# A change to a kernel

A Trainium2 kernel in raw Bass. Each change is traced through the code before it is run; then its result is given, and at the end why.

## The inputs

From the reference program:

~~~python
D_MODEL = 1024
BATCH = 1
SEQ = 2048
DEPTH = 1
D_MIX = D_MODEL
D_HYENA = D_MIX // 2
D_POOL = D_MIX - D_HYENA
HYENA_ORDER = 2
SHORT_CONV = 3
FILTER_EMB = 33
FILTER_HIDDEN = 64
FILTER_INNER = 2
DECAY_TARGET = 1e-2
FAST_DECAY_PCT = 0.3
SLOW_DECAY_PCT = 1.5
POOL_WINDOWS = (2, 4, 8, 16)
N_POOL_GROUPS = len(POOL_WINDOWS)
POOL_GROUP = D_POOL // N_POOL_GROUPS
D_HY_STREAMS = (HYENA_ORDER + 1) * D_HYENA
D_IN_PROJ = D_HY_STREAMS + D_HYENA + 2 * D_POOL
DEEPNORM_ALPHA = (2.0 * DEPTH) ** 0.25
DEEPNORM_BETA = (8.0 * DEPTH) ** -0.25
LN_EPS = 1e-5
kernel_name = "hybrid_hyena_pool_adaln_deepnorm_encoder"
_drawn_inputs = setup_inputs
def setup_inputs(seed: int = 0) -> dict:
    key = jax.random.key(seed)
    ks = jax.random.split(key, 21)
    f32 = jnp.float32
    def nrm(k, shape, scale):
        return jax.random.normal(k, shape, f32) * scale
    n = DEPTH
    return {
        "x": nrm(ks[0], (BATCH, SEQ, D_MODEL), 1.0),
        "c": nrm(ks[1], (BATCH, D_MODEL), 1.0),
        "w_ada": nrm(ks[2], (n, D_MODEL, 3 * D_MODEL), 0.5 * D_MODEL ** -0.5),
        "b_ada": nrm(ks[3], (n, 3 * D_MODEL), 0.02),
        "w_in": nrm(ks[4], (n, D_MODEL, D_IN_PROJ), D_MODEL ** -0.5),
        "b_in": nrm(ks[5], (n, D_IN_PROJ), 0.02),
        "conv_w": nrm(ks[6], (n, SHORT_CONV, D_HY_STREAMS), SHORT_CONV ** -0.5),
        "conv_b": nrm(ks[7], (n, D_HY_STREAMS), 0.02),
        "filt_w1": nrm(ks[8], (n, FILTER_EMB, FILTER_HIDDEN), FILTER_EMB ** -0.5),
        "filt_b1": nrm(ks[9], (n, FILTER_HIDDEN), 0.1),
        "filt_w_inner": nrm(ks[10], (n, FILTER_INNER, FILTER_HIDDEN, FILTER_HIDDEN), FILTER_HIDDEN ** -0.5),
        "filt_b_inner": nrm(ks[11], (n, FILTER_INNER, FILTER_HIDDEN), 0.1),
        "filt_w_out": nrm(ks[12], (n, FILTER_HIDDEN, HYENA_ORDER * 2 * D_HYENA),
                          FILTER_HIDDEN ** -0.5 * (SEQ / 8.0) ** -0.5),
        "filt_freq": 1.0 + nrm(ks[13], (n, FILTER_HIDDEN), 0.1),
        "hyena_bias": nrm(ks[14], (n, HYENA_ORDER, D_HYENA), 1.0),
        "pool_w": nrm(ks[15], (n, N_POOL_GROUPS, POOL_GROUP, POOL_GROUP), POOL_GROUP ** -0.5),
        "pool_scale": 1.0 + nrm(ks[16], (n, D_POOL), 0.1),
        "w_out": nrm(ks[17], (n, D_MIX, D_MODEL), D_MIX ** -0.5 * DEEPNORM_BETA),
        "b_out": nrm(ks[18], (n, D_MODEL), 0.02),
        "ln_g": 1.0 + nrm(ks[19], (n, D_MODEL), 0.05),
        "ln_b": nrm(ks[20], (n, D_MODEL), 0.02),
    }
def setup_inputs(seed=0):
    import zlib
    import numpy as np
    out = dict(_drawn_inputs(seed))
    spreads = {}
    factors = {'b_in': 3.832, 'pool_scale': 8.0, 'b_out': 8.0, 'ln_b': 2.95}
    for name, (base, spread) in spreads.items():
        noise = np.random.default_rng([zlib.crc32(name.encode()), seed]).standard_normal(out[name].shape)
        drawn = base * np.exp(spread * noise) if base else spread * noise
        out[name] = jnp.asarray(drawn.astype(out[name].dtype))
    for name, factor in factors.items():
        out[name] = (out[name] * factor).astype(out[name].dtype)
    return out
~~~

## The kernel

This version passes the check below. Parts that the changes do not touch are left out, as marked.

~~~python
from contextlib import ExitStack
import math
import numpy as np
import concourse.bass as bass
from concourse import mybir
F32 = mybir.dt.float32
F32R = mybir.dt.float32r
ALU = mybir.AluOpType
ACT = mybir.ActivationFunctionType
P = 128
D = 1024
L = 2048
DH = 512
NF = 2 * L
KT = D // P
PROJ = 3 * DH + DH + 2 * DH
EMB, HID = 33, 64
GS = L // P
GF = NF // P
NU = 16
CH = 512
# ... lines 22 to 24 left out
PAD = 8
# ... lines 26 to 29 left out
def _hilo(a, axis):
    hi = _round12(a)
    lo = _round12(np.asarray(a, np.float64) - hi)
    return np.ascontiguousarray(np.stack([hi, lo], axis=axis))
def shape_tables():
    tau = 2 * np.pi
    def row(slot, t1, t2):
        q = slot // 2
        ang = tau * ((q * (64 * t1 + t2)) % NF) / NF
        v = np.where(slot % 2 == 0, np.cos(ang), -np.sin(ang))
        return np.where(slot == 0, 1.0, np.where(slot == 1, 1.0 - 2.0 * (t1 % 2), v))
    p = np.arange(P)
    t1, j = p % 32, p // 32
    slot, jo = p // 2, p % 2
    g = np.arange(GS)[:, None, None]
# ... lines 45 to 51 stand in the diff
        back[:, :, jj, :] = (np.where(mine, parts[0], 0.0) * (2.0 / NF)).transpose(0, 2, 1)
    iw1 = _hilo(back, 3)
    n = np.arange(64)
    ang = tau * ((n[:, None] * n[None, :]) % 64) / 64
    c, s = np.cos(ang), np.sin(ang)
    gen = np.block([[c, -s], [s, c]])
    k = np.arange(32)
    a0 = tau * ((n[:, None] * k) % 64) / 64
    a32 = tau * ((n[:, None] * (32 + 64 * k)) % NF) / NF
    first = np.zeros((P, P))
    first[0:64, 0:32], first[0:64, 64:96] = np.cos(a0), -np.sin(a0)
    first[0:64, 64] = 1.0 - 2.0 * (n % 2)
    first[64:128, 32:64], first[64:128, 96:128] = np.cos(a32), -np.sin(a32)
    first_inv = first.T.copy()
    first_inv[0] *= 0.5
    first_inv[64] *= 0.5
    at_row = np.array([64 * i + 32 * (t2 // 16 % 2) + 16 * (t2 // 32) + t2 % 16 for i in range(2) for t2 in range(64)])
    side_by_side = np.array([2 * r + i for i in range(2) for r in range(64)])
    def of_filter(a):
        out = np.zeros_like(a)
        out[np.ix_(at_row, side_by_side)] = a
        return out
    def forward(mats):
        out = np.zeros((P, 2, P))
        for i in range(2):
            out[at_row, i, :] = mats[i]
        return out
    def backward(mats):
        out = np.zeros((P, 2, P))
        for i in range(2):
            out[:, i, at_row] = mats[i]
        return out
    f32 = np.float32
    t = np.linspace(0.0, 1.0, L, dtype=f32)[:, None]
    bands = (EMB - 1) // 2
    w = f32(2.0 * math.pi / L) * np.arange(L, dtype=f32)[:, None]
    f = np.linspace(1e-4, bands - 1, bands, dtype=f32)[None, :]
    fw = (f * w).astype(np.float64)
    z = np.concatenate([t, np.cos(fw), -np.sin(fw)], axis=-1).astype(f32)
    deltas = np.linspace(math.log(1e-2) / 1.5, math.log(1e-2) / 0.3, DH, dtype=f32)
# ... lines 92 to 99 stand in the diff
        for i in range(h):
            edge[gi, 0, i] = win / (i + h)
        for i in range(h - 1):
            edge[gi, 1, PAD - 1 - i] = win / (1 + i + h)
    return {
        "t_w1f": w1f, "t_w1s": w1s, "t_iw1": iw1,
        "t_kgen": _hilo(of_filter(gen), 1), "t_kfirst": _hilo(of_filter(first), 1),
        "t_fwd": _hilo(forward((first, gen)), 2), "t_inv": _hilo(backward((first_inv, gen.T)), 2),
        "t_z": np.ascontiguousarray(z2), "t_decay": np.ascontiguousarray(dec),
# ... lines 109 to 115 stand in the diff
    nc.tensor.matmul(out, w[0], m[1], start=False, stop=False, skip_group_check=True)
    return nc.tensor.matmul(out, w[1], m[0], start=False, stop=stop, skip_group_check=True)
def f32(ap):
    return ap.bitcast(F32)
def plain(eng, sem, value):
    eng.wait_ge(sem, value)
def after(eng, sem, count):
    if not (isinstance(count, int) and count <= 0):
        eng.wait_ge(sem, count)
U = 4
# ... lines 126 to 149 left out
class Scope:
    def __init__(self, nc, tag):
        self.nc, self.tag, self.ctx, self.semaphores = nc, tag, ExitStack(), []
# ... lines 153 to 159 left out
    def sb(self, name, shape, dt=F32):
        return self.ctx.enter_context(self.nc.sbuf_tensor(f"{self.tag}_{name}", shape, dt))
    def ps(self, name, shape):
        return self.ctx.enter_context(self.nc.psum_tensor(f"{self.tag}_{name}", shape, F32))
    def sem(self, name):
        self.semaphores.append(self.nc.alloc_semaphore(f"{self.tag}_{name}"))
        return self.semaphores[-1]
    def sems(self, name, n=2):
# ... lines 168 to 280 stand in the diff
                dve.wait_ge(w_in[k], 16)
                if k == 0:
                    dve.wait_ge(silu_done, 1)
                    nc.vector.tensor_scalar(acc[:, :], wa[:, 0, 0:2 * D], c_silu[:, 0:1], None,
                                            ALU.mult).then_inc(acc_done, 1)
                else:
                    dve.wait_ge(acc_done, k)
# ... lines 288 to 301 stand in the diff
                        nc.vector.scalar_tensor_tensor(out=arg[:, a, :], in0=turn[:, a, :], scalar=-c,
                                                       in1=arg[:, a, :], op0=ALU.mult, op1=ALU.add).then_inc(step, 1)
                        n += 1
# ... lines 305 to 332 stand in the diff
                    nc.scalar.activation(turn[:, a, :], arg[:, a, :], ACT.Copy, scale=1.0 / (2 * math.pi),
                                         bias=MAGIC).then_inc(turn_done[a], 1)
                    act.wait_ge(turn_done[a], 2 * layer + 1)
                    nc.scalar.activation(turn[:, a, :], turn[:, a, :], ACT.Copy, bias=-MAGIC).then_inc(turn_done[a], 1)
# ... lines 337 to 350 stand in the diff
            if 0 <= n - lag < units:
                step(n - lag)
def pair_rows(seq, u):
# ... lines 354 to 373 stand in the diff
        block = s.block()
# ... lines 375 to 445 stand in the diff
                dve.wait_ge(hi_done[r3], n // 3 + 1)
                if n >= 3:
                    dve.wait_ge(s1_done[(n - 3) % 2], (n - 3) // 2 + 1)
                nc.vector.tensor_tensor(klo[r3][:, :, :], kf[r3][:, :, :], f32(khi[r3][:, :, :]),
                                        ALU.subtract).then_inc(lo_done[r3], 1)
            staggered(N, (window, 0), (low, 1))
        @block.scalar
        def _(act):
            def high(n):
                r3 = n % 3
                act.wait_ge(k_done[r3], n // 3 + 1)
                if n >= 3:
                    act.wait_ge(s1_done[(n - 3) % 2], (n - 3) // 2 + 1)
                nc.scalar.activation(khi[r3][:, :, :], kf[r3][:, :, :], ACT.Copy).then_inc(hi_done[r3], 1)
            def evac(n):
                act.wait_ge(s1_done[n % 2], n // 2 + 1)
                after(act, stored[n % 4], 16 * (n // 4))
                nc.scalar.activation(xo[n % 4][:, :, :], s1_ps[n % 2][:, :, :], ACT.Copy).then_inc(evac_done[n % 2], 1)
            staggered(N, (high, 0), (evac, 3))
TILES = (0, 1, 2, 3, 16, 20, 17, 21, 18, 22, 19, 23, 4, 5, 6, 7, 8, 12, 9, 13, 10, 14, 11, 15)
# ... lines 466 to 473 left out
class Steps:
    def __init__(self, lo, hi, first, tables):
        self.lo, self.hi = lo, hi
        self.chunk, self.out, self.post, self.turn = ({g - first + lo: x for g, x in table.items()} for table in tables)
    def due(self, table, step, lag=0):
        return table.get(step - lag) if step < self.hi else None
def plan_steps(*stages):
    spans, at, first = [], [], 0
# ... lines 482 to 490 left out
    turn = {g + 1: q // 4 for g, q in post.items() if q % 4 == 3 and TILES[q // 4] < 8}
    assert len(post) == len(at) and max(post) < first
    return [Steps(*span, (chunk, out, post, turn)) for span in spans]
class Projection:
    def __init__(self, nc, t, s):
# ... lines 496 to 501 left out
        self.row = s.sb("row", [P, L + 2 * PAD])
        self.cv = s.sb("cv", [P, L])
        self.side = s.sb("side", [P, 2, CH])
# ... lines 505 to 511 left out
        self.w_in, self.consts, self.pad_set, self.eye_in = s.sem("w_in"), s.sem("consts"), s.sem("pad_set"), s.sem("eye_in")
        self.conv_step, self.row_used = s.sem("conv_step"), s.sem("row_used")
        self.whi_done, self.wlo_done, self.prj_done, self.bank_read = (
            s.sems(n) for n in ("whi_done", "wlo_done", "prj_done", "bank_read"))
    def load_consts(self, sp):
        t = self.t
        with self.nc.allow_non_contiguous_dma(reason="columns of small vectors"):
# ... lines 519 to 543 left out
    def half_chunk(self, pe, q, half):
        n, c, b, bank = q // 4, q % 4, q // 4 % 2, q % 2
# ... lines 546 to 549 left out
        cols = slice(c * CH, (c + 1) * CH)
        for k in range(4 * half, 4 * half + 4):
            mm = mm3(self.nc, self.pp[bank][:, :], (self.whi[b][:, k, :], self.wlo[b][:, k, :]),
# ... lines 553 to 559 left out
    def to_row(self, act, q):
# ... lines 561 to 565 left out
        self.nc.scalar.activation(self.row[:, PAD + c * CH:PAD + (c + 1) * CH], self.pp[q % 2][:, :], ACT.Identity,
                                  bias=self.b_in[:, col:col + 1]).then_inc(self.bank_read[q % 2], 1)
# ... lines 568 to 573 left out
    def conv(self, dve, q):
# ... lines 575 to 577 left out
        rows = [self.row[:, PAD - 1 + i + c * CH:PAD - 1 + i + (c + 1) * CH] for i in range(3)]
# ... lines 579 to 588 left out
class Turned:
    def __init__(self, nc, s, pj, px, first, base):
        self.nc, self.pj, self.first, self.base = nc, pj, first, base
        self.st = [pj.side[:, b, :].rearrange("p (g c) -> p g c", g=4) for b in range(2)]
        self.px = px
        self.tr_done, self.tr_read, self.st_stored = (s.sems(n) for n in ("tr_done", "tr_read", "st_stored"))
# ... lines 595 to 599 left out
    def turn(self, pe, n, part):
        i = n - self.first
        j, use = part % 2, 2 * i + part // 2
# ... lines 603 to 606 left out
        src = self.pj.cv[:, :].rearrange("p (q g) -> p g q", g=GS)
# ... lines 608 to 611 left out
        j, use = part % 2, 2 * (n - self.first) + part // 2
# ... lines 613 to 615 left out
    def store(self, sp, vx, n, part):
        i = n - self.first
        j, use = part % 2, 2 * i + part // 2
        sp.wait_ge(self.tr_read[j], use + 1)
        col = P * (self.base + i)
        sp.dma_start(vx[:, 4 * part:4 * part + 4, col:col + P], self.st[j][:, :, :]).then_inc(self.st_stored[j], 16)
# ... lines 622 to 625 left out
    def __init__(self, nc, s, pj, first, base):
        self.nc, self.pj, self.first, self.base = nc, pj, first, base
        self.sg = pj.side
        self.gated = s.sems("gated")
        self.stored = s.sems("stored_c", 4)
# ... lines 631 to 650 left out
        cols = slice(c * CH, (c + 1) * CH)
        self.nc.vector.tensor_tensor(self.pj.cv[:, cols], self.pj.cv[:, cols], self.sg[:, c % 2, :],
                                     ALU.mult).then_inc(self.gated[c % 2], 1)
    def store(self, sp, dst, q):
        c = q % 4
        sp.wait_ge(self.gated[c % 2], 2 * self.pair(q) + c // 2 + 1)
        cols = slice(c * CH, (c + 1) * CH)
        sp.dma_start(dst[self.base + self.pair(q), :, cols], self.pj.cv[:, cols]).then_inc(self.stored[c], 16)
# ... lines 659 to 671 left out
    def __init__(self, nc, s, pj, first, base):
        super().__init__(nc, s, pj, first, base)
        self.lv = s.sb("lv", [P, 2, CH + 2 * PAD])
        self.p = s.sb("pooled", [P, CH])
        self.phl = s.sb("phl", [P, 2, CH], F32R)
        self.pw = s.sb("pw", [P, 4, P])
        self.pwhl = s.sb("pwhl", [P, 2, 4, P], F32R)
        self.px = [s.ps(f"px{b}", [P, CH]) for b in range(2)]
        self.pw_in, self.pwhi_done, self.pwlo_done, self.pool_step, self.phi_done, self.plo_done, self.mix_done, self.mixed = (
            s.sem(n) for n in ("pw_in", "pwhi_done", "pwlo_done", "pool_step", "phi_done", "plo_done", "mix_done", "mixed"))
    def index(self, q):
        return 4 * self.pair(q) + q % 4
    def load(self, sp):
        src = self.pj.t["pool_w"][0, :, :, :].rearrange("g c d -> c g d")
        sp.dma_start(self.pw[:, :, :], src).then_inc(self.pw_in, 16)
# ... lines 687 to 703 left out
        row, step = self.pj.row, self.steps(q)
        self.pj.row_ready(dve, q)
        src, at0, n, k = row, PAD + c * CH - h, 1, 0
# ... lines 707 to 770 left out
        ps = [s.ps(f"ps{b}", [P, 2, CH]) for b in range(2)]
        tabs_in, copied, hi_done, lo_done = s.sem("tabs_in"), s.sem("copied"), s.sem("hi_done"), s.sem("lo_done")
        xt_in, u_done, uhi_done, ulo_done = (s.sems(n, 4) for n in ("xt_in", "u_done", "uhi_done", "ulo_done"))
        a_in, stored, mm_done, even_out, odd_out = (
            s.sems(n) for n in ("a_in", "stored", "mm_done", "even_out", "odd_out"))
        block = s.block()
        N = 2 * NU
# ... lines 778 to 793 left out
            def store(n):
                sp.wait_ge(even_out[n % 2], n // 2 + 1)
                sp.wait_ge(odd_out[n % 2], n // 2 + 1)
                sp.dma_start(pair_rows(kfreq[n // NU], n % NU), out[n % 2][:, :, :]).then_inc(stored[n % 2], 16)
# ... lines 798 to 995 left out
        tab = [s.sb(f"tab{b}", [P, 2, P], F32R) for b in range(3)]
        xo = [s.sb(f"xo{b}", [P, 2, DH]) for b in range(3)]
        ps = [s.ps(f"ps{b}", [P, 2, CH]) for b in range(2)]
        z_in, tab_in, stored = (s.sems(n, 3) for n in ("z_in", "tab_in", "stored"))
# ... lines 1000 to 1007 left out
            def load(n):
                if n >= 3:
                    sp.wait_ge(lo_done[(n - 3) % 2], (n - 3) // 2 + 1)
                    sp.wait_ge(mm_done[(n - 3) % 2], (n - 3) // 2 + 1)
                sp.dma_start(z[n % 3][:, :], vx_rows(vx, n)[:, :, 0:DH]).then_inc(z_in[n % 3], 16)
                sp.dma_start(f32(tab[n % 3][:, :, :]), tabs["w1s"][n, :, :, :]).then_inc(tab_in[n % 3], 16)
            def store(n):
                sp.wait_ge(out0[n % 2], n // 2 + 1)
                sp.wait_ge(out1[n % 2], n // 2 + 1)
                sp.dma_start(group_rows(xseq, n), xo[n % 3][:, :, :]).then_inc(stored[n % 3], 16)
# ... lines 1018 to 1105 left out
def spectrum_product(nc, tag, tabs, t, pj, xseq, kfreq, bseq, gt, g2, plan, vx=None):
# ... lines 1107 to 1124 left out
        ahi_done, alo_done, u_done, swap_done, straight_done, turn_done, y_done, yhi_done, ylo_done, b_done, out_done, stored = (
            s.sem(n) for n in ("ahi_done", "alo_done", "u_done", "swap_done", "straight_done", "turn_done", "y_done",
                               "yhi_done", "ylo_done", "b_done", "out_done", "stored"))
# ... lines 1128 to 1147 left out
            def store(n):
                sp.wait_ge(out_done, n + 1)
                sp.dma_start(pair_rows(bseq, n), out[:, :, :]).then_inc(stored, 16)
# ... lines 1151 to 1338 left out
        xo = [s.sb(f"xo{b}", [P, 2, DH]) for b in range(2)]
# ... lines 1340 to 1342 left out
        x_in, x1_in, itab_in, ftab_in, inv_done, z_done, zhi_done, zlo_done, fwd_done, out0, out1, stored = (
            s.sems(n) for n in ("x_in", "x1_in", "itab_in", "ftab_in", "inv_done", "z_done", "zhi_done", "zlo_done",
                                "fwd_done", "out0", "out1", "stored"))
# ... lines 1346 to 1358 left out
            def store(n):
                r, used = n % 2, n // 2
                sp.wait_ge(out0[r], used + 1)
                sp.wait_ge(out1[r], used + 1)
                sp.dma_start(group_rows(xseq, n), xo[r][:, :, :]).then_inc(stored[r], 16)
# ... lines 1364 to 1494 left out
        tab = [s.sb(f"tab{b}", [P, 2, 2, P], F32R) for b in range(4)]
        wf = [s.sb(f"wf{b}", [P, D]) for b in range(2)]
        gate = s.sb("gate", [P, D])
# ... lines 1498 to 1501 left out
        eye_in, gate_in, ya_in, bias_in = (s.sem(n) for n in ("eye_in", "gate_in", "ya_in", "bias_in"))
        z_done, tr_done = s.sems("z_done"), s.sems("tr_done")
        x_in, tab_in = s.sems("x_in", 4), s.sems("tab_in", 4)
        hi_done, lo_done, mm_done, y_done, w_in, w_scaled, whi_done, wlo_done = (
            s.sems(n) for n in ("hi_done", "lo_done", "mm_done", "y_done", "w_in", "w_scaled", "whi_done", "wlo_done"))
# ... lines 1507 to 1510 left out
            def load(n):
                if n >= 4:
                    sp.wait_ge(lo_done[n % 2], (n - 4) // 2 + 1)
                    sp.wait_ge(mm_done[n % 2], (n - 4) // 2 + 1)
                sp.dma_start(x[n % 4][:, :, :], group_rows(bseq, n)).then_inc(x_in[n % 4], 16)
                sp.dma_start(f32(tab[n % 4][:, :, :, :]), tabs["iw1"][n, :, :, :, :]).then_inc(tab_in[n % 4], 16)
# ... lines 1517 to 1601 left out
def output_norm(nc, t, ya, yp, whl, gate_bias, out):
    with Scope(nc, "out") as s:
# ... lines 1604 to 1615 left out
        ps = [s.ps(f"ps{b}", [P, 2, CH]) for b in range(2)]
        consts, eps_set = s.sem("consts"), s.sem("eps_set")
        yb_in = s.sems("yb_in", 4)
        x_in, hi_done, lo_done, mm_done, step, skip_done, sum_done, var_done, root_done, scaled, o_done, stored = (
# ... lines 1620 to 1623 left out
        def _(sp):
            def load_yb(c):
                cols = slice(c * CH, (c + 1) * CH)
                sp.dma_start(yb[:, :, cols], yp[:, :, cols].rearrange("k p t -> p k t")).then_inc(yb_in[c], 16)
            def load(it, b):
                r, used = at(it, b, 2)
                after(sp, skip_done[r], used)
                row = P * (U * it + b)
                src = t["x"][0, row:row + P, :] if isinstance(it, int) else t["x"][0, bass.ds(row, P), :]
                sp.dma_start(x[r][:, :], src).then_inc(x_in[r], 16)
                if isinstance(it, int) and U * it + b == 1:
                    sp.dma_start(ln_g[:, :], t["ln_g"][0, :].partition_broadcast(P)).then_inc(consts, 16)
                    sp.dma_start(ln_b[:, :], t["ln_b"][0, :].partition_broadcast(P)).then_inc(consts, 16)
                    for c in range(1, 4):
                        load_yb(c)
            def store(it, b):
                r, used = at(it, b, 2)
                sp.wait_ge(o_done[r], used + 1)
                row = P * (U * it + b)
                dst = out[0, row:row + P, :] if isinstance(it, int) else out[0, bass.ds(row, P), :]
                sp.dma_start(dst, o[r][:, :]).then_inc(stored[r], 16)
# ... lines 1645 to 1649 left out
        def _(pe):
            def unit(it, b):
                r, used = at(it, b, 2)
                after(pe, sum_done[r], used)
                for part in range(2):
                    pe.wait_ge(lo_done[r], 2 * used + part + 1)
                    for h in range(2):
                        cols = slice(h * CH, (h + 1) * CH)
                        for k in range(4 * part, 4 * part + 4):
                            mm = mm3(nc, ps[r][:, h, :], (yhi[r][:, k, :], ylo[r][:, k, :]),
# ... lines 1660 to 1663 left out
        def _(act):
            def high(it, b):
                r, used = at(it, b, 2)
                cols = bass.ds(P * (U * it + b), P)
# ... lines 1668 to 1684 left out
        def _(dve):
            def low(it, b):
                r, used = at(it, b, 2)
                cols = bass.ds(P * (U * it + b), P)
                dve.wait_ge(hi_done[r], 2 * used + 1)
                after(dve, mm_done[r], used)
                nc.vector.tensor_tensor(ylo[r][:, 0:4, :], ya[:, :, cols],
                                        f32(yhi[r][:, 0:4, :]), ALU.subtract).then_inc(lo_done[r], 1)
                dve.wait_ge(hi_done[r], 2 * used + 2)
                nc.vector.tensor_tensor(ylo[r][:, 4:8, :], yb[:, :, cols],
                                        f32(yhi[r][:, 4:8, :]), ALU.subtract).then_inc(lo_done[r], 1)
            def skip(it, b):
# ... lines 1697 to 1699 left out
                nc.vector.scalar_tensor_tensor(out=res[r][:, :], in0=x[r][:, :], scalar=ALPHA, in1=gate_bias[:, :],
                                               op0=ALU.mult, op1=ALU.add).then_inc(skip_done[r], 1)
            def norm(it, b):
# ... lines 1703 to 1712 left out
                nc.vector.tensor_tensor(res[r][:, :], ps[r][:, :, :].rearrange("p a b -> p (a b)"), res[r][:, :],
                                        ALU.add).then_inc(sum_done[r], 1)
                dve.wait_ge(sum_done[r], used + 1)
# ... lines 1716 to 1723 left out
                nc.vector.scalar_tensor_tensor(out=res[r][:, :], in0=res[r][:, :], scalar=mv[r][:, 0:1], in1=ln_g[:, :],
                                               op0=ALU.subtract, op1=ALU.mult).then_inc(scaled[r], 1)
# ... lines 1726 to 1734 left out
                nc.vector.scalar_tensor_tensor(out=o[r][:, :], in0=res[r][:, :], scalar=sm[r][:, 3:4], in1=ln_b[:, :],
                                               op0=ALU.mult, op1=ALU.add).then_inc(o_done[r], 1)
            pipeline(dve, GS, [(low, 0), (skip, 0), (norm, 1)])
def encoder_layer(nc, t, out):
    def scratch(name, shape):
        return nc.dram_tensor(name, shape, F32, kind="Internal").ap()
    kseq = scratch("kseq", [2, NF, DH])
# ... lines 1742 to 1745 left out
    g2 = scratch("g2", [4, P, L])
    yp = scratch("yp", [4, P, L])
    rows = scratch("rows", [2, D])
    tabs = {n: t["t_" + n] for n in ("w1f", "kgen", "kfirst", "fwd", "inv")}
    for n in ("w1s", "iw1"):
        tabs[n] = scratch("own_" + n, list(t["t_" + n].shape))
# ... lines 1752 to 1761 stand in the diff
            vf, sig, sp1, btw, sp2 = plan_steps(
                (-5, 33, range(-4, 33)),
                (-1, 17, [-1, 0, 1, 2, 4, 5, 6, 8, 9, 10, 12, 14, 16]),
                (-1, 18, range(-1, 18)),
# ... lines 1766 to 1774 left out
        with (nc.sbuf_tensor("ya", [P, 4, L], F32, side="right") as ya,
              nc.sbuf_tensor("gate_bias", [P, D], F32, side="right") as gate_bias,
              nc.sbuf_tensor("whl", [P, 2, KT, D], F32R, side="right") as whl):
            last_inverse(nc, t, tabs, bseq[1], rows, g2, ya, gate_bias, whl)
            output_norm(nc, t, ya, yp, whl, gate_bias, out)
_INS = ["x", "c", "w_ada", "b_ada", "w_in", "b_in", "conv_w", "conv_b", "filt_w1", "filt_b1", "filt_w_inner",
        "filt_b_inner", "filt_w_out", "filt_freq", "hyena_bias", "pool_w", "pool_scale", "w_out", "b_out",
        "ln_g", "ln_b"]
def kernel(**inputs):
# ... lines 1784 to 1789 left out
    given = {name: _np.ascontiguousarray(inputs[name]) for name in _INS}
# ... lines 1791 to 1797 left out
~~~

## The check

Each version is built for the chip and then run in the instruction-level simulator with its race detector on. The run must end, and the outputs must be finite and agree with the reference within bounds. A version can fail by a data race, a semaphore race, a deadlock, NaN or inf, wrong values, a read of memory that it has not written, or a refusal by the build. The simulator fills memory that was never written with NaN and refuses most reads of bytes that still belong to an earlier tile.

## Change 1, to the kernel above

~~~diff
--- before.py
+++ after.py
@@ -45,7 +45,9 @@
     same = (j[:, None] % 2) == jo[None, :]
     parts = [row(slot[None, None, :], t1[None, :, None] + 32 * h, 16 * j[None, :, None] + g) * same for h in range(2)]
     w1s = _hilo(parts[0], 2)
-    w1f = _hilo(np.stack(parts, 2), 3)
+    turned = parts[1][:, ::-1, :]
+    first_half = np.arange(GS)[:, None, None] < GS // 2
+    w1f = _hilo(np.stack([np.where(first_half, parts[0], turned), np.where(first_half, turned, parts[0])], 2), 3)
     back = np.zeros((GS, P, 2, P))
     for jj in range(2):
         mine = same & ((j // 2) == jj)[:, None]
@@ -92,8 +94,10 @@
     dec = np.exp((-t * np.abs(deltas)[None, :]).astype(np.float64)).astype(f32)
     def grouped(a):
         return a.reshape(32, 4, GS, -1).transpose(2, 1, 0, 3).reshape(GS, P, -1)
-    z2 = np.concatenate([grouped(z).reshape(L, EMB).T, grouped(z[::-1]).reshape(L, EMB).T], 0)
-    dec = np.stack([grouped(dec), grouped(dec[::-1])], 2)
+    def both_ways(a):
+        return a[:GS // 2], a[GS // 2:][::-1]
+    z2 = np.concatenate([a.reshape(L // 2, EMB).T for a in both_ways(grouped(z))], 0)
+    dec = np.stack(both_ways(grouped(dec)), 2)
     edge = np.ones((4, 2, PAD))
     for gi, win in enumerate(WINDOWS):
         h = win // 2
@@ -109,7 +113,16 @@
         "t_edge": np.ascontiguousarray(edge, f32), "t_eye": np.eye(P, dtype=f32),
     }
 def laid_out(given):
-    return {"t_xt": np.ascontiguousarray(given["x"][0].T),
+    wl = np.zeros((P, 3, P), np.float32)
+    for half in range(2):
+        rows, cols = slice(EMB * half, EMB * half + EMB), slice(HID * half, HID * half + HID)
+        wl[rows, 0, cols] = given["filt_w1"][0]
+        wl[cols, 1:3, cols] = given["filt_w_inner"][0].transpose(1, 0, 2)
+    net = np.stack([given["filt_b1"][0], *given["filt_b_inner"][0], given["filt_freq"][0]], 1)
+    cols = np.concatenate([np.concatenate([net, net], 0), given["c"][0].reshape(KT, P).T,
+                           given["b_ada"][0, 0:2 * D].reshape(2 * KT, P).T], 1)
+    return {"t_wl": wl, "t_cols": np.ascontiguousarray(cols),
+            "t_xt": np.ascontiguousarray(given["x"][0].T),
             "t_win": np.ascontiguousarray(given["w_in"][0].reshape(KT, P, PROJ // P, P).transpose(2, 1, 0, 3))}
 def mm3(nc, out, w, m, start, stop):
     nc.tensor.matmul(out, w[0], m[0], start=start, stop=False, skip_group_check=True)
@@ -168,113 +181,117 @@
         return [self.sem(f"{name}{i}") for i in range(n)]
     def block(self):
         return self.ctx.enter_context(self.nc.Block())
-def front(nc, t, hfil, wfil, tabs, scale1, shift, rows):
+class Filters:
+    def __init__(self, nc, s):
+        self.hfil = s.sb("hfil", [P, 2, GS // 2, P], F32R)
+        self.wfil = [s.sb(f"wfil{x}", [P, 2, 2, DH], F32R) for x in range(2)]
+        self.dec = s.sb("dec", [P, GS // 2, 2, DH])
+        self.tab = [s.sb(f"tab{b}", [P, 2, 2, P], F32R) for b in range(3)]
+        self.gate = s.sb("gate", [1, 2, D])
+        self.bias = s.sb("bias", [1, 2, DH])
+        self.e0 = s.sb("e0", [1, P])
+        self.dec_in, self.tab_in = s.sems("dec_in", GS // 2), s.sems("tab_in", 3)
+        self.rows_out, self.bias_in, self.e0_set, self.crossed = (
+            s.sem(n) for n in ("rows_out", "bias_in", "e0_set", "crossed"))
+    def group(self, m):
+        return GS - 1 - m // 2 if m % 2 else m // 2
+    def load_tab(self, pool, tabs, m):
+        pool.dma_start(self.tab[m % 3][:, :, :, :], tabs["w1f"][self.group(m), :, :, :, :]).then_inc(self.tab_in[m % 3], 16)
+def front(nc, t, fl, tabs, scale1, shift, rows):
     MAGIC = 1.5 * 2.0 ** 23
     C1 = 6.28125
     C2 = 2 * math.pi - C1
     PI = 3.1415925
-    HL = L // 2
     with Scope(nc, "net") as s:
-        feat = s.sb("feat", [P, L])
+        feat = s.sb("feat", [P, L // 2])
         wl = s.sb("wl", [P, 3, P])
-        cols = s.sb("cols", [P, 4])
-        arg = s.sb("arg", [P, 2, HL])
-        turn = s.sb("turn", [P, 2, HL])
-        h = s.sb("h", [P, 2, HL])
+        cols = s.sb("cols", [P, 28])
+        arg = s.sb("arg", [P, 2, CH])
+        turn = s.sb("turn", [P, 2, CH])
+        h = s.sb("h", [P, 2, CH])
         wa = s.sb("wa", [P, KT, 3 * D])
         acc = s.sb("acc", [P, 2 * D])
         wraw = s.sb("wraw", [P, 2, DH])
-        c_in = s.sb("c_in", [P, KT])
         c_silu = s.sb("c_silu", [P, KT])
-        b_cols = s.sb("b_cols", [P, 16])
         b_gate = s.sb("b_gate", [1, D])
         b_out = s.sb("b_out", [1, D])
-        gate = s.sb("gate", [1, 2, D])
         ones = s.sb("ones", [P, 1])
-        ps = s.ps("ps", [P, 4, CH])
+        ps = s.ps("ps", [P, 2, CH])
         ps_cols = s.ps("ps_cols", [P, 16])
         ps_gate = s.ps("ps_gate", [P, 2, CH])
-        zeroed, loaded, step, split_hi, split_lo = (
-            s.sem(n) for n in ("zeroed", "loaded", "step", "split_hi", "split_lo"))
+        ones_set, cols_in, net_in, step, split_hi, split_lo = (
+            s.sem(n) for n in ("ones_set", "cols_in", "net_in", "step", "split_hi", "split_lo"))
         lin_done, arg_done, turn_done, fold_done, sin_done = (
             s.sems(n) for n in ("lin_done", "arg_done", "turn_done", "fold_done", "sin_done"))
-        w_in, g_in = s.sems("w_in", KT), s.sems("g_in")
+        w_in, g_in = s.sems("w_in", KT), s.sems("g_in", KT)
         wraw_in, whi_done, wlo_done = (s.sem(n) for n in ("wraw_in", "whi_done", "wlo_done"))
-        c_loaded, b_loaded, silu_done, acc_done, sum_done, cols_done, gate_done, prod_done, rows_out = (
-            s.sem(n) for n in ("c_loaded", "b_loaded", "silu_done", "acc_done", "sum_done", "cols_done",
-                               "gate_done", "prod_done", "rows_out"))
+        b_loaded, silu_done, acc_done, vec_done, gate_summed, cols_done, gate_done, prod_done = (
+            s.sem(n) for n in ("b_loaded", "silu_done", "acc_done", "vec_done", "gate_summed", "cols_done",
+                               "gate_done", "prod_done"))
         block = s.block()
-        psf = ps[:, :, :].rearrange("p (a c) b -> p a (c b)", a=2)
         @block.sync
         def _(sp):
-            sp.dma_start(feat[0:2 * EMB, :], t["t_z"][:, :]).then_inc(loaded, 16)
-            with nc.allow_non_contiguous_dma(reason="columns of small vectors"):
-                for half in range(2):
-                    hs = slice(64 * half, 64 * half + 64)
-                    for c, src in ((0, t["filt_b1"]), (3, t["filt_freq"])):
-                        sp.dma_start(cols[hs, c:c + 1], src.rearrange("o p -> p o")).then_inc(loaded, 16)
-                    sp.dma_start(cols[hs, 1:3], t["filt_b_inner"][0, :, :].rearrange("i p -> p i")).then_inc(loaded, 16)
-            sp.wait_ge(zeroed, 1)
-            for half in range(2):
-                hs = slice(64 * half, 64 * half + 64)
-                sp.dma_start(wl[EMB * half:EMB * half + EMB, 0, hs], t["filt_w1"][0, :, :]).then_inc(loaded, 16)
-                sp.dma_start(wl[hs, 1:3, hs], t["filt_w_inner"][0, :, :, :].rearrange("i a b -> a i b")).then_inc(loaded, 16)
-            for k in range(KT):
+            sp.dma_start(wl[:, :, :], t["t_wl"][:, :, :]).then_inc(net_in, 16)
+            sp.dma_start(feat[0:2 * EMB, :], t["t_z"][:, :]).then_inc(net_in, 16)
+            for k in range(4):
                 sp.dma_start(wa[:, k, 0:2 * D], t["w_ada"][0, k * P:(k + 1) * P, 0:2 * D]).then_inc(w_in[k], 16)
             osrc = t["filt_w_out"][0, :, :].rearrange("f (o r d) -> f o r d", o=2, r=2)
             for r in range(2):
                 sp.dma_start(wraw[64 * r:64 * r + 64, :, :], osrc[:, :, r, :]).then_inc(wraw_in, 16)
-            wsrc = t["w_ada"][0, :, :].rearrange("(k p) n -> p k n", p=P)
-            for q in range(2):
-                cols_q = slice(2 * D + q * CH, 2 * D + (q + 1) * CH)
-                sp.dma_start(wa[:, :, cols_q], wsrc[:, :, cols_q]).then_inc(g_in[q], 16)
-            with nc.allow_non_contiguous_dma(reason="columns of small vectors"):
-                sp.dma_start(b_cols[:, :], t["b_ada"][0, 0:2 * D].rearrange("(k p) -> p k", p=P)).then_inc(b_loaded, 16)
+            for k in range(4, KT):
+                sp.dma_start(wa[:, k, 0:2 * D], t["w_ada"][0, k * P:(k + 1) * P, 0:2 * D]).then_inc(w_in[k], 16)
             sp.dma_start(b_gate[:, :], t["b_ada"][:, 2 * D:3 * D]).then_inc(b_loaded, 16)
             sp.dma_start(b_out[:, :], t["b_out"]).then_inc(b_loaded, 16)
+            sp.dma_start(fl.bias[0:1, :, :], t["hyena_bias"][0:1, :, :]).then_inc(fl.bias_in, 16)
+            for k in range(KT):
+                sp.dma_start(wa[:, k, 2 * D:3 * D], t["w_ada"][0, k * P:(k + 1) * P, 2 * D:3 * D]).then_inc(g_in[k], 16)
+                if k == 3:
+                    sp.dma_start(fl.dec[:, 0, :, :], t["t_decay"][0, :, :, :]).then_inc(fl.dec_in[0], 16)
+            for half in range(2):
+                sp.wait_ge(whi_done, 1)
+                sp.wait_ge(wlo_done, 1)
+                sp.dma_start(f32(fl.wfil[1][64 - 64 * half:128 - 64 * half, :, :, :]),
+                             f32(fl.wfil[0][64 * half:64 * half + 64, :, :, :])).then_inc(fl.crossed, 16)
+            for i in range(1, GS // 2):
+                sp.dma_start(fl.dec[:, i, :, :], t["t_decay"][i, :, :, :]).then_inc(fl.dec_in[i], 16)
             sp.wait_ge(prod_done, 1)
             sp.wait_ge(gate_done, 1)
-            sp.dma_start(rows, gate[:, :, :]).then_inc(rows_out, 16)
-            sp.wait_ge(rows_out, 16)
+            sp.dma_start(rows, fl.gate[:, :, :]).then_inc(fl.rows_out, 16)
         @block.gpsimd
         def _(pool):
-            nc.gpsimd.memset(wl[:, :, :], 0.0).then_inc(zeroed, 1)
-            pool.wait_ge(zeroed, 1)
-            nc.gpsimd.memset(ones[:, :], 1.0).then_inc(zeroed, 1)
-            pool.wait_ge(whi_done, 1)
-            nc.gpsimd.tensor_tensor(wfil[:, 1, :, :], wraw[:, :, :], f32(wfil[:, 0, :, :]),
-                                    ALU.subtract).then_inc(wlo_done, 1)
-            pool.wait_ge(wlo_done, 1)
+            for m in range(3):
+                fl.load_tab(pool, tabs, m)
+            nc.gpsimd.memset(ones[:, :], 1.0).then_inc(ones_set, 1)
+            nc.gpsimd.memset(fl.e0[:, :], 0.0).then_inc(fl.e0_set, 1)
+            pool.wait_ge(fl.e0_set, 1)
+            nc.gpsimd.memset(fl.e0[:, 0:1], 1.0).then_inc(fl.e0_set, 1)
         @block.tensor
         def _(pe):
             def layer_product(layer):
-                src, k = (feat, 2 * EMB) if layer == 0 else (h[:, :, :].rearrange("p a b -> p (a b)"), P)
+                src, k = (feat[:, :].rearrange("p (a c) -> p a c", a=2), 2 * EMB) if layer == 0 else (h, P)
                 for a in range(2):
                     if layer:
                         pe.wait_ge(sin_done[a], layer)
-                    for c in range(2 * a, 2 * a + 2):
-                        mm = nc.tensor.matmul(ps[:, c, :], wl[0:k, layer, :], src[0:k, c * CH:(c + 1) * CH],
-                                              start=True, stop=True)
-                    mm.then_inc(lin_done[a], 1)
-            def gate_product(q):
-                pe.wait_ge(g_in[q], 16)
-                for k in range(KT):
-                    mm = nc.tensor.matmul(ps_gate[0:1, q, :], c_silu[:, k:k + 1],
-                                          wa[:, k, 2 * D + q * CH:2 * D + (q + 1) * CH], start=k == 0, stop=k == KT - 1)
-                mm.then_inc(sum_done, 1)
-            pe.wait_ge(loaded, 11 * 16)
+                    nc.tensor.matmul(ps[:, a, :], wl[0:k, layer, :], src[0:k, a, :], start=True,
+                                     stop=True).then_inc(lin_done[a], 1)
+            pe.wait_ge(net_in, 32)
             layer_product(0)
             layer_product(1)
             layer_product(2)
             pe.wait_ge(silu_done, 1)
-            gate_product(0)
-            gate_product(1)
-            pe.wait_ge(zeroed, 2)
+            for k in range(KT):
+                pe.wait_ge(g_in[k], 16)
+                for q in range(2):
+                    mm = nc.tensor.matmul(ps_gate[0:1, q, :], c_silu[:, k:k + 1],
+                                          wa[:, k, 2 * D + q * CH:2 * D + (q + 1) * CH], start=k == 0, stop=k == KT - 1,
+                                          skip_group_check=True)
+            mm.then_inc(gate_summed, 1)
+            pe.wait_ge(ones_set, 1)
             pe.wait_ge(acc_done, KT)
             for j in range(16):
                 mm = nc.tensor.matmul(ps_cols[:, j:j + 1], acc[:, j * P:(j + 1) * P], ones[:, :], start=True, stop=True,
                                       skip_group_check=True)
-            mm.then_inc(sum_done, 1)
+            mm.then_inc(vec_done, 1)
         @block.vector
         def _(dve):
             def weigh(k):
@@ -288,14 +305,14 @@
                     nc.vector.scalar_tensor_tensor(out=acc[:, :], in0=wa[:, k, 0:2 * D], scalar=c_silu[:, k:k + 1],
                                                    in1=acc[:, :], op0=ALU.mult, op1=ALU.add).then_inc(acc_done, 1)
             n = 0
+            dve.wait_ge(cols_in, 16)
             for layer in range(3):
                 for a in range(2):
                     dve.wait_ge(lin_done[a], layer + 1)
                     if layer:
                         dve.wait_ge(sin_done[a], layer)
-                    nc.vector.tensor_scalar(arg[:, a, :], psf[:, a, :], cols[:, layer:layer + 1], cols[:, 3:4],
+                    nc.vector.tensor_scalar(arg[:, a, :], ps[:, a, :], cols[:, layer:layer + 1], cols[:, 3:4],
                                             ALU.add, ALU.mult).then_inc(arg_done[a], 1)
-                weigh(3 * layer)
                 for a in range(2):
                     dve.wait_ge(turn_done[a], 2 * layer + 2)
                     for c in (C1, C2):
@@ -305,28 +322,32 @@
                         dve.wait_ge(step, n)
                     nc.vector.tensor_scalar(arg[:, a, :], arg[:, a, :], PI, -PI, ALU.min,
                                             ALU.max).then_inc(fold_done[a], 1)
-                for k in range(3 * layer + 1, min(3 * layer + 3, KT)):
-                    weigh(k)
+                weigh(layer)
             for a in range(2):
-                gs = slice(8 * a, 8 * a + 8)
+                gs = slice(4 * a, 4 * a + 4)
                 dve.wait_ge(split_hi, a + 1)
-                nc.vector.tensor_tensor(hfil[:, 1, gs, :], h[:, a, :].rearrange("p (g c) -> p g c", c=P),
-                                        f32(hfil[:, 0, gs, :]), ALU.subtract).then_inc(split_lo, 1)
-            dve.wait_ge(b_loaded, 48)
-            dve.wait_ge(sum_done, 3)
-            nc.vector.tensor_tensor(shift[:, :], ps_cols[:, 0:8], b_cols[:, 0:8], ALU.add).then_inc(cols_done, 1)
-            nc.vector.scalar_tensor_tensor(out=scale1[:, :], in0=ps_cols[:, 8:16], scalar=1.0, in1=b_cols[:, 8:16],
+                nc.vector.tensor_tensor(fl.hfil[:, 1, gs, :], h[:, a, :].rearrange("p (g c) -> p g c", c=P),
+                                        f32(fl.hfil[:, 0, gs, :]), ALU.subtract).then_inc(split_lo, 1)
+            dve.wait_ge(whi_done, 1)
+            nc.vector.tensor_tensor(fl.wfil[0][:, 1, :, :], wraw[:, :, :], f32(fl.wfil[0][:, 0, :, :]),
+                                    ALU.subtract).then_inc(wlo_done, 1)
+            for k in range(3, KT):
+                weigh(k)
+            dve.wait_ge(b_loaded, 32)
+            dve.wait_ge(gate_summed, 1)
+            nc.vector.tensor_tensor(fl.gate[:, 0, :], ps_gate[0:1, :, :].rearrange("p a b -> p (a b)"), b_gate[:, :],
+                                    ALU.add).then_inc(gate_done, 1)
+            dve.wait_ge(vec_done, 1)
+            nc.vector.tensor_tensor(shift[:, :], ps_cols[:, 0:8], cols[:, 12:20], ALU.add).then_inc(cols_done, 1)
+            nc.vector.scalar_tensor_tensor(out=scale1[:, :], in0=ps_cols[:, 8:16], scalar=1.0, in1=cols[:, 20:28],
                                            op0=ALU.add, op1=ALU.add).then_inc(cols_done, 1)
-            nc.vector.tensor_tensor(gate[:, 0, :], ps_gate[0:1, :, :].rearrange("p a b -> p (a b)"), b_gate[:, :],
-                                    ALU.add).then_inc(gate_done, 1)
             dve.wait_ge(gate_done, 1)
-            nc.vector.tensor_tensor(gate[:, 1, :], b_out[:, :], gate[:, 0, :], ALU.mult).then_inc(prod_done, 1)
+            nc.vector.tensor_tensor(fl.gate[:, 1, :], b_out[:, :], fl.gate[:, 0, :], ALU.mult).then_inc(prod_done, 1)
         @block.scalar
         def _(act):
-            with nc.allow_non_contiguous_dma(reason="columns of small vectors"):
-                act.dma_start(c_in[:, :], t["c"].rearrange("o (k p) -> p (o k)", p=P)).then_inc(c_loaded, 16)
-            act.wait_ge(c_loaded, 16)
-            nc.scalar.activation(c_silu[:, :], c_in[:, :], ACT.Silu).then_inc(silu_done, 1)
+            act.dma_start(cols[:, :], t["t_cols"][:, :]).then_inc(cols_in, 16)
+            act.wait_ge(cols_in, 16)
+            nc.scalar.activation(c_silu[:, :], cols[:, 4:12], ACT.Silu).then_inc(silu_done, 1)
             for layer in range(3):
                 for a in range(2):
                     act.wait_ge(arg_done[a], layer + 1)
@@ -337,14 +358,13 @@
                 for a in range(2):
                     act.wait_ge(fold_done[a], layer + 1)
                     nc.scalar.activation(h[:, a, :], arg[:, a, :], ACT.Sin).then_inc(sin_done[a], 1)
-                if layer == 1:
-                    act.wait_ge(wraw_in, 32)
-                    nc.scalar.activation(wfil[:, 0, :, :], wraw[:, :, :], ACT.Copy).then_inc(whi_done, 1)
             for a in range(2):
-                gs = slice(8 * a, 8 * a + 8)
+                gs = slice(4 * a, 4 * a + 4)
                 act.wait_ge(sin_done[a], 3)
-                nc.scalar.activation(hfil[:, 0, gs, :], h[:, a, :].rearrange("p (g c) -> p g c", c=P),
+                nc.scalar.activation(fl.hfil[:, 0, gs, :], h[:, a, :].rearrange("p (g c) -> p g c", c=P),
                                      ACT.Copy).then_inc(split_hi, 1)
+            act.wait_ge(wraw_in, 32)
+            nc.scalar.activation(fl.wfil[0][:, 0, :, :], wraw[:, :, :], ACT.Copy).then_inc(whi_done, 1)
 def staggered(units, *steps):
     for n in range(units + max(lag for _, lag in steps)):
         for step, lag in steps:
@@ -354,20 +374,14 @@
     return seq[256 * u:256 * u + 256, :].rearrange("(i p) c -> p i c", i=2)
 def group_rows(seq, g):
     return seq.rearrange("(p m g) c -> p g m c", m=2, g=GS)[:, g, :, :]
-def filter_stage1(nc, t, tabs, hfil, wfil, kseq):
+def filter_stage1(nc, t, tabs, fl, kseq):
     with Scope(nc, "fs1") as s:
-        e0 = s.sb("e0", [1, P])
-        bias = s.sb("bias", [1, 2, DH])
-        tab = [s.sb(f"tab{b}", [P, 2, 2, P], F32R) for b in range(3)]
-        dec = [s.sb(f"dec{b}", [P, 2, DH]) for b in range(3)]
         kf = [s.sb(f"k{b}", [P, 2, DH]) for b in range(3)]
         khi = [s.sb(f"khi{b}", [P, 2, DH], F32R) for b in range(3)]
         klo = [s.sb(f"klo{b}", [P, 2, DH], F32R) for b in range(3)]
         xo = [s.sb(f"xo{b}", [P, 2, DH]) for b in range(4)]
         gen_ps = [s.ps(f"gen{b}", [P, 2, CH]) for b in range(2)]
         s1_ps = [s.ps(f"s1{b}", [P, 2, CH]) for b in range(2)]
-        loaded, e0_set = s.sem("loaded"), s.sem("e0_set")
-        dec_in, tab_in = s.sems("dec_in", 3), s.sems("tab_in", 3)
         k_done, hi_done, lo_done = (s.sems(n, 3) for n in ("k_done", "hi_done", "lo_done"))
         gen_done, s1_done, evac_done = (s.sems(n) for n in ("gen_done", "s1_done", "evac_done"))
         stored = s.sems("stored", 4)
@@ -375,71 +389,62 @@
         N = 2 * GS
         @block.sync
         def _(sp):
-            sp.dma_start(bias[0:1, :, :], t["hyena_bias"][0:1, :, :]).then_inc(loaded, 16)
-            def load(n):
-                g = n // 2
-                if n % 2 == 0:
-                    if g >= 3:
-                        last = 2 * (g - 3) + 1
-                        sp.wait_ge(k_done[last % 3], last // 3 + 1)
-                    sp.dma_start(dec[g % 3][:, :, :], t["t_decay"][g, :, :, :]).then_inc(dec_in[g % 3], 16)
-            def store(n):
+            for n in range(N):
                 sp.wait_ge(evac_done[n % 2], n // 2 + 1)
-                sp.dma_start(group_rows(kseq[n % 2], n // 2), xo[n % 4][:, :, :]).then_inc(stored[n % 4], 16)
-            for n in range(4):
-                load(n)
-            staggered(N, (store, 4), (lambda n: load(n + 4) if n + 4 < N else None, 1))
+                sp.dma_start(group_rows(kseq[n % 2], fl.group(n // 2)), xo[n % 4][:, :, :]).then_inc(stored[n % 4], 16)
             for b in range(4):
                 sp.wait_ge(stored[b], 16 * N // 4)
+            sp.wait_ge(fl.rows_out, 16)
         @block.gpsimd
         def _(pool):
-            nc.gpsimd.memset(e0[:, :], 0.0).then_inc(e0_set, 1)
-            pool.wait_ge(e0_set, 1)
-            nc.gpsimd.memset(e0[:, 0:1], 1.0).then_inc(e0_set, 1)
-            for g in range(GS):
-                if g >= 3:
-                    last = 2 * (g - 3) + 1
-                    pool.wait_ge(s1_done[last % 2], last // 2 + 1)
-                pool.dma_start(tab[g % 3][:, :, :, :], tabs["w1f"][g, :, :, :, :]).then_inc(tab_in[g % 3], 16)
+            for m in range(3, GS):
+                last = 2 * (m - 3) + 1
+                pool.wait_ge(s1_done[last % 2], last // 2 + 1)
+                fl.load_tab(pool, tabs, m)
         @block.tensor
         def _(pe):
             def gen(n):
-                r, g, o = n % 2, n // 2, n % 2
+                r, m, o = n % 2, n // 2, n % 2
+                i, x = m // 2, m % 2
                 if n >= 2:
                     pe.wait_ge(k_done[(n - 2) % 3], (n - 2) // 3 + 1)
+                if m == 1 and o == 0:
+                    pe.wait_ge(fl.crossed, 32)
                 for part, (a, b) in enumerate(((0, 0), (0, 1), (1, 0))):
                     for h in range(2):
                         hs = slice(64 * h, 64 * h + 64)
-                        mm = nc.tensor.matmul(gen_ps[r][:, h, :], hfil[hs, a, g, :], wfil[hs, b, o, :],
-                                              start=part == 0, stop=part == 2 and (g > 0 or h == 1), skip_group_check=True)
-                if g == 0:
-                    mm = nc.tensor.matmul(gen_ps[r][:, 0, :], e0[:, :], bias[0:1, o, :], start=False, stop=True,
+                        mm = nc.tensor.matmul(gen_ps[r][:, h, :], fl.hfil[hs, a, i, :], fl.wfil[x][hs, b, o, :],
+                                              start=part == 0, stop=part == 2 and (m > 0 or h == 1), skip_group_check=True)
+                if m == 0:
+                    mm = nc.tensor.matmul(gen_ps[r][:, 0, :], fl.e0[:, :], fl.bias[0:1, o, :], start=False, stop=True,
                                           skip_group_check=True)
                 mm.then_inc(gen_done[r], 1)
             def stage1(n):
-                r, g, r3 = n % 2, n // 2, n % 3
+                r, m, r3 = n % 2, n // 2, n % 3
+                x = m % 2
                 pe.wait_ge(lo_done[r3], n // 3 + 1)
-                pe.wait_ge(tab_in[g % 3], 16 * (g // 3) + 16)
+                pe.wait_ge(fl.tab_in[m % 3], 16 * (m // 3) + 16)
                 after(pe, evac_done[r], n // 2)
                 for h in range(2):
-                    for part, (a, m) in enumerate(((0, khi), (0, klo), (1, khi))):
+                    for part, (a, k) in enumerate(((0, khi), (0, klo), (1, khi))):
                         for jj in range(2):
                             js = slice(64 * jj, 64 * jj + 64)
-                            mm = nc.tensor.matmul(s1_ps[r][:, jj, :], tab[g % 3][js, h, a, :], m[r3][js, h, :],
+                            to = jj if h == x else 1 - jj
+                            mm = nc.tensor.matmul(s1_ps[r][:, to, :], fl.tab[m % 3][js, h, a, :], k[r3][js, h, :],
                                                   start=h == 0 and part == 0, stop=h == 1 and part == 2,
                                                   skip_group_check=True)
                 mm.then_inc(s1_done[r], 1)
-            pe.wait_ge(loaded, 16)
-            pe.wait_ge(e0_set, 2)
+            pe.wait_ge(fl.bias_in, 16)
+            pe.wait_ge(fl.e0_set, 2)
             staggered(N, (gen, 0), (stage1, 3))
         @block.vector
         def _(dve):
             def window(n):
-                r3, g = n % 3, n // 2
+                r3, m = n % 3, n // 2
                 dve.wait_ge(gen_done[n % 2], n // 2 + 1)
-                dve.wait_ge(dec_in[g % 3], 16 * (g // 3) + 16)
+                dve.wait_ge(fl.dec_in[m // 2], 16)
                 after(dve, lo_done[r3], n // 3)
-                nc.vector.tensor_tensor(kf[r3][:, :, :], gen_ps[n % 2][:, :, :], dec[g % 3][:, :, :],
+                nc.vector.tensor_tensor(kf[r3][:, :, :], gen_ps[n % 2][:, :, :], fl.dec[:, m // 2, :, :],
                                         ALU.mult).then_inc(k_done[r3], 1)
             def low(n):
                 r3 = n % 3
@@ -1752,10 +1757,10 @@
     with Scope(nc, "all") as s:
         scale1 = s.sb("scale1", [P, KT])
         shift = s.sb("shift", [P, KT])
-        with (nc.sbuf_tensor("hfil", [P, 2, GS, P], F32R, side="right") as hfil,
-              nc.sbuf_tensor("wfil", [P, 2, 2, DH], F32R, side="right") as wfil):
-            front(nc, t, hfil, wfil, tabs, scale1, shift, rows)
-            filter_stage1(nc, t, tabs, hfil, wfil, kseq)
+        with Scope(nc, "flt") as f:
+            fl = Filters(nc, f)
+            front(nc, t, fl, tabs, scale1, shift, rows)
+            filter_stage1(nc, t, tabs, fl, kseq)
         with Scope(nc, "prj") as u:
             pj = Projection(nc, t, u)
             gt = Gated(nc, u, pj, 16, 0)
~~~

### Trace

1. The diff, hunk by hunk.
   - `shape_tables`: `w1f` gets row-reversed `parts[1]`, with the halves swapped for g >= 8. `t_z` becomes [66, 1024] and `t_decay` [8, P, 2, 512].
   - `laid_out`: new `t_wl` [P, 3, P] and `t_cols` [P, 28].
   - `Filters`: SBUF `hfil`, `wfil` x2, `dec`, `tab` x3, `gate`, `bias`, `e0`, plus semaphores.
   - `front`: half-size `feat`, `arg`, `turn`, `h`; `ps` takes 2 banks; new load order; low split of `wfil` on Vector; per-k gate products.
   - `filter_stage1`: group order `group(m)`, second weights `wfil[1]`, bank choice `to`, resident `dec`.
   - `encoder_layer`: `Scope(nc, "flt")` encloses both calls.

2. Host layouts. `net` has 4 columns (b1, two inner biases, freq), `c` takes 4:12, and `b_ada` takes 12:28 with shift at 12:20 and scale at 20:28. The reads `cols[:, 3:4]`, `cols[:, 4:12]`, `cols[:, 12:20]` and `cols[:, 20:28]` match. In `t_wl`, rows 0:33 and 33:66 hold `filt_w1`, and layer 0 reads `wl[0:66]`. Every byte read is loaded.

3. Does the reversed group agree? Position l = 64a + 16b + g sits at partition 32b + a of group g. L-1-l has a to 31-a, b to 3-b and g to 15-g, so it is partition 127-p of group 15-g. `z2` puts group i on half 0 and group 15-i on half 1. For m = 0 (i = 0, x = 0), h = 0 gives group 0 forward, and h = 1 gives group 15 with the reverse weights. `turned = parts[1][:, ::-1, :]` undoes the partition reversal, and `to = 1 - jj` undoes the half swap. For m = 1, `group` is 15. Half 1 is forward and `wfil[1][64:128]` comes from `wfil[0][0:64]`; half 0 is turned, as the `np.where` for g >= 8 gives. For m = 15, i = 7 and the group is 8, still in that branch. The values agree.

4. Semaphores in `front`. `net_in` reaches 32 from two DMAs. `b_loaded` gets 2 x 16 = 32, the value waited for. Vector waits `cols_in` before the first `arg` write. `ps[:, a]` is rewritten in layer 1 only after `sin_done[a]` >= 1, which follows the `arg` read. `c_silu` is ready by `silu_done` before both `weigh(0)` and the gate product. `acc_done` counts k = 0, 1, 2 in the layers, then 3 to 7, to 8 = KT. The gate products go to two banks, each started at k = 0 and stopped at k = 7. No circular wait appears.

5. Removed waits. `rows_out` used to be waited for before the scope closed. Its source is now `fl.gate`, in the outer scope, and `sp.wait_ge(fl.rows_out, 16)` ends the second block. `zeroed` went with the memset of `wl`, now loaded whole.

6. Crossing. The copy into `fl.wfil[1]` waits for `whi_done` and `wlo_done`. The PE waits `fl.crossed` 32 before m = 1, o = 0, the first use of x = 1. Two DMAs share that semaphore, but only the full total is waited for, so both have landed.

7. Stage 1 loads. `tab[m % 3]` for m = 3 waits for `s1_done[1]` >= 1, which is unit n = 1, the last reader of m = 0. The table wait at m = 15 is 16*5+16 = 96, the sixth load of slot 0. `dec_in[m // 2]` has one load each, i = 0 in mid-loop and 1 to 7 later. These close.

8. Bank order in `stage1`. With x = 0 and h = 0, jj = 1 writes bank 1 from rows 64:128; next, h = 1, part 0, jj = 0 writes bank 1 from rows 0:64. Formerly each jj kept its own bank. Can two row tiles meet in one bank? The Trainium skill's PSUM page says different row tiles may not write one bank x quadrant at once, and that this raises a collision; no wait stands between these two matmuls. This is a hazard on the chip. Whether the simulator checks it between two PE instructions is not shown.

9. PSUM space. `front` uses 2 + 1 + 2 = 5 banks; `fs1` uses 4 x 2 = 8 banks after `net` closes. It fits.

10. SBUF while `net` is open, in bytes per partition. A one-partition tensor reserves its bytes on all partitions.
   - `Filters`: hfil 2*8*128*4 = 8192; wfil 2 x 8192 = 16384; dec 8*2*512*4 = 32768; tab 3 x 2048 = 6144; gate 8192; bias 4096; e0 512. The sum is 76288.
   - `net`: feat 4096; wl 1536; cols 112; arg, turn and h 12288; wa 8*3072*4 = 98304; acc 8192; wraw 4096; c_silu 32; b_gate 4096; b_out 4096; ones 4. The sum is 136852.
   - `all`: scale1 and shift, 64.
   - The total is 213204, before any padding.

11. The limit. The Trainium skill's SBUF page gives 224 KiB active less 16 KiB of descriptor scratch: 229376 - 16384 = 212992. The total exceeds it by 212 bytes. Does anything overlap in lifetime? `Scope(nc, "flt")` is entered before `front`, so all of `Filters` lives beside `net`; `all` is open as well. While `net` was open the old sum was 24576 for `hfil` and `wfil`, 161428 for `net` and 64, or 186068. The growth comes mainly from the resident `dec`, the doubled `wfil`, and the tables moved out of `fs1`. The builder's setup in the kernel entry is left out, so an unusual scratch size cannot be excluded.

12. Weighing. Values and waits hold in steps 2 to 7. Two faults remain: the allocation, 212 bytes over the stated space and met at build time on every schedule, and the row-tile bank meeting of step 8, possible only once it runs. The allocation comes first. The forecast is a refusal for lack of SBUF space when the last `net` tensors are allocated.

Verdict before the run: the build refuses it (chance of passing: 22 in 100).

### Result

The version failed with a data race.

~~~text
PsumBankConflict: PSUM bank conflict (core 0): PE WRITE(fs1_s10) and the earlier PE WRITE(fs1_s10) both use PSUM bank 5, partitions 0-31, and nothing orders them: the earlier instruction is PE instruction #70 and engine PE is only synchronized with PE instructions through #52. PSUM collision: two Tensor Engine matmuls from different row tiles (stationary operands at SBUF partitions 64 and 0, tiling mode 64x128) write the same PSUM bank quadrant (partitions 0-127 and 0-127) without ordering. The PE array runs different row tiles of one tiling mode concurrently; on trn2 this is NRT error 1004 (PSUM_COLLISION) at 4 or more fp32 columns per matmul and silently wrong sums at 1-2 columns.
Prior Instruction I-466 :  PE Matmult out=[dt.float32@fs1_s10_set+512:[[1024, 128], [1, 512]]] in=[dt.float32r@fs1_khi0_set+65536:[[1024, 64], [1, 512]], dt.float32r@flt_tab0_set+32896:[[512, 64], [1, 128]]] start_tensor_calc=False stop_tensor_calc=False tile_size=(64, 128) tile_position=(64, 0) 
Current Instruction I-467 :  PE Matmult out=[dt.float32@fs1_s10_set+512:[[1024, 128], [1, 512]]] in=[dt.float32r@fs1_khi0_set+512:[[1024, 64], [1, 512]], dt.float32r@flt_tab0_set+256:[[512, 64], [1, 128]]] start_tensor_calc=False stop_tensor_calc=False tile_size=(64, 128) tile_position=(0, 0) 
~~~

## Trying a fix

Step 8 found this: I-466 is `h = 0, jj = 1` from partition 64, I-467 is `h = 1, jj = 0` from partition 0, both into `fs1_s10` bank 5. `to` depends on `h`. Reversing both halves in odd `m` gives each row tile one bank per unit, without extra waits.

~~~diff
--- before.py
+++ after.py
@@ -46,7 +46,7 @@
     parts = [row(slot[None, None, :], t1[None, :, None] + 32 * h, 16 * j[None, :, None] + g) * same for h in range(2)]
     w1s = _hilo(parts[0], 2)
-    turned = parts[1][:, ::-1, :]
+    turned = [part[:, ::-1, :] for part in parts]
     first_half = np.arange(GS)[:, None, None] < GS // 2
-    w1f = _hilo(np.stack([np.where(first_half, parts[0], turned), np.where(first_half, turned, parts[0])], 2), 3)
+    w1f = _hilo(np.stack([np.where(first_half, parts[h], turned[1 - h]) for h in range(2)], 2), 3)
     back = np.zeros((GS, P, 2, P))
     for jj in range(2):
@@ -96,5 +96,5 @@
         return a.reshape(32, 4, GS, -1).transpose(2, 1, 0, 3).reshape(GS, P, -1)
     def both_ways(a):
-        return a[:GS // 2], a[GS // 2:][::-1]
+        return a[:GS // 2], a[GS // 2:][::-1, ::-1]
     z2 = np.concatenate([a.reshape(L // 2, EMB).T for a in both_ways(grouped(z))], 0)
     dec = np.stack(both_ways(grouped(dec)), 2)
@@ -430,5 +430,5 @@
                         for jj in range(2):
                             js = slice(64 * jj, 64 * jj + 64)
-                            to = jj if h == x else 1 - jj
+                            to = 1 - jj if x else jj
                             mm = nc.tensor.matmul(s1_ps[r][:, to, :], fl.tab[m % 3][js, h, a, :], k[r3][js, h, :],
                                                   start=h == 0 and part == 0, stop=h == 1 and part == 2,
~~~

Features and decay of half 1 are now stored with partitions reversed: even `m` needs no turn, odd `m` turns both halves, so tables and `to` agree. Units n and n + 2 may swap row tiles in a bank, but `evac_done[r]` stands between them. Shapes, counts and space are unchanged. The risk is a reversal error giving wrong values, or a later fault that the conflict hid; both look small. Chance of passing: 87 in 100.

The patched version passed the check.

The run confirms the patched version's values and ordering in the simulator; it was not run on a chip. The patch cures the fault: within a unit each bank now has one row tile, and across units `evac_done[r]`, which was already there, orders any swap. No wait was added, and the halved features, the resident `dec` and the group order all stay. The three hunks were tested only together.

## Why change 1 failed

The deciding rule is in the message and in the Trainium skill's PSUM page: different row tiles may not write one bank x quadrant at the same time. Queue order does not prevent it. Before the change the output was `s1_ps[r][:, jj, :]`, so each bank kept one row tile whatever `h` was. A chip would be harmed: at 512 fp32 columns both sources give error 1004 (not run on a chip).

The trace in hindsight. Step 8 found the exact pair, but closed with "Whether the simulator checks it between two PE instructions is not shown". The list of failures under "The check" does not name a PSUM bank conflict; the message shows that the simulator does check it between two PE instructions, and it was counted as a data race. Step 12 then ranked it below the allocation, though the printed loop reaches it in unit 0 with no wait between the two matmuls, in fixed program order.

Step 12 went wrong with "Two faults remain: the allocation, 212 bytes over the stated space and met at build time on every schedule", and so did the forecast of a refusal. The sums of steps 10 and 11 hold (76288 + 136852 + 64 = 213204; 229376 - 16384 = 212992; old sum with `net` open 186068). What was assumed is that the page's approximate 208 KiB is this build's exact limit. The run reached `fs1` instructions, and the patched version keeps every one of these allocations, so the allocation was no fault of this version. The build accepted at least 212 bytes more than the page's figure; the builder's actual limit is not printed. A margin that thin should not have outranked a collision with both instructions named.

To carry over. When a change lets the output bank of K-split matmuls depend on something besides the row half, list the pair (stationary start partition, PSUM bank) for all matmuls with no wait between them, including across the outer-loop boundary. Two different row tiles of one tiling mode that write one bank quadrant with nothing but queue order between them can collide, even though both are on the Tensor Engine queue.
